# A change to a kernel

A Trainium2 kernel in raw Bass. Each change is traced through the code before it is run; then its result is given, and at the end why.

## The inputs

From the reference program:

~~~python
D_MODEL = 1024
BATCH = 1
SEQ = 128
DEPTH = 2
DEC_BATCH = 1
DEC_SEQ = 256
PAST_LEN = 128
GRID_W = 64
EPS = 1e-6
N_MOD = 6
POOL_GROUPS = 4
POOL_WINDOWS = (2, 4, 8, 16)
POOL_DIM = D_MODEL // 2
POOL_GROUP_DIM = POOL_DIM // POOL_GROUPS
ATT_HEADS = 4
ATT_QK_DIM = 64
ATT_V_DIM = 2 * ATT_QK_DIM
ATT_QK_TOTAL = ATT_HEADS * 2 * ATT_QK_DIM
ATT_DIM = ATT_HEADS * ATT_V_DIM
ROPE_BASE = 10000.0
Q_BLOCK = 128
SSD_DIM = D_MODEL // 2
SSD_HEAD_DIM = 64
SSD_HEADS = SSD_DIM // SSD_HEAD_DIM
SSD_GROUPS = 2
SSD_STATE = 128
SSD_CONV_W = 3
SSD_CHUNK = 128
SSD_XBC_DIM = SSD_DIM + 2 * SSD_GROUPS * SSD_STATE
MIX_DIM = POOL_DIM + ATT_DIM + SSD_DIM
IN_SIZES = (POOL_DIM, ATT_QK_TOTAL, ATT_QK_TOTAL, ATT_DIM, SSD_DIM, SSD_XBC_DIM, 2 * SSD_HEADS)
IN_DIM = sum(IN_SIZES)
FFN_DIM = ((8 * D_MODEL // 3 + 127) // 128) * 128
FFN_CONV_W = 3
kernel_name = 'hybrid_flow_prefix_trunk'
~~~

The reference program's inputs, by name, type and shape:

~~~text
x_prompt: float32 [1, 128, 1024]
x_sample: float32 [1, 256, 1024]
c: float32 [1, 1024]
cache_attn_k: float32 [1, 2, 128, 4, 2, 64]
cache_attn_v: float32 [1, 2, 128, 4, 128]
state_ssd: float32 [1, 2, 2, 8, 64, 128]
c_ctx: float32 [1024]
w_mod: float32 [2, 1024, 6144]
b_mod: float32 [2, 6144]
norm1_g: float32 [2, 1024]
w_in: float32 [2, 1024, 3600]
pool_w: float32 [2, 4, 128, 128]
pool_scale: float32 [2, 512]
att_lambda: float32 [2, 4, 64]
att_subln_g: float32 [2, 128]
ssd_conv_w: float32 [2, 3, 1024]
ssd_conv_b: float32 [2, 1024]
ssd_dt_bias: float32 [2, 2, 8]
ssd_A_log: float32 [2, 2, 8]
ssd_D: float32 [2, 8]
ssd_norm_g: float32 [2, 512]
w_gate: float32 [2, 1024, 3072]
b_gate: float32 [2, 3072]
w_branch: float32 [2, 1536, 1024]
w_out: float32 [2, 1024, 1024]
norm2_g: float32 [2, 1024]
ffn_w_up: float32 [2, 1024, 5632]
ffn_conv_w: float32 [2, 3, 5632]
ffn_conv_b: float32 [2, 5632]
ffn_w_down: float32 [2, 2816, 1024]
final_norm_g: float32 [1024]
~~~

## The kernel

This version passes the check below. Parts that the changes do not touch are left out, as marked.

~~~python
from contextlib import ExitStack
import numpy as np
import concourse.bass as bass
from concourse import mybir
F32 = mybir.dt.float32
F32R = mybir.dt.float32r
ALU = mybir.AluOpType
ACT = mybir.ActivationFunctionType
AX = mybir.AxisListType
P = 128
D = 1024
KT = D // P
# ... lines 13 to 18 left out
T = CTX0 + SEQ
# ... lines 20 to 22 left out
HEADS = 4
QK = 64
SCALE = QK ** -0.5
# ... lines 26 to 31 left out
FT = FFN // P
NEG = -1e30
XBC, UU, QQ, KK, VV, ZZ, GATE, BRANCH, OUT, UP, DOWN = (
# ... lines 35 to 41 left out
BANKS = 4
LN_EXP = "natural_log_exp_and_others"
DOWN_CUTS = ((0, 8), (8, 15), (15, FT))
UNITS = ([(XBC, j, 0) for j in range(8)] + [(UU, j, 0) for j in range(4)] + [(QQ, j, 0) for j in range(4)]
# ... lines 46 to 49 left out
NU = len(UNITS)
U_OF = {u: i for i, u in enumerate(UNITS)}
AHEAD = 3
NRAW, NMOD, NHL = 4, 2, 3
JOINT = 3
MODT = 6 * KT
# ... lines 56 to 60 left out
MIX0 = U_OF[(ZZ, 0, 0)]
UU0, BRANCH0, OUT0 = U_OF[(UU, 0, 0)], U_OF[(BRANCH, 0, 0)], U_OF[(OUT, 0, 0)]
POOL_LO = frozenset(range(AHEAD, AHEAD + 8))
# ... lines 64 to 76 stand in the diff
def lo_number(n):
    return LO_NUMBER[n]
def done_after(u):
# ... lines 80 to 87 left out
def mod_places():
    tiles = [(l, m) for l in range(DEPTH) for m in range(MODT)][MOD_HEAD:]
    units = [(0, u) for u in FRONT] + [(0, u) for u in LATE]
    units += [(0, UP0 + 3 * i + 2) for i in range(14)] + [(0, DOWN0 + i) for i in range(22)]
    units += [(1, MIX0 - 12 + i) for i in range(12)] + [(1, UP0 + 5 * i + 4) for i in range(MODT - MOD_G2)]
# ... lines 93 to 97 left out
MODS = [(l, u) for l in range(DEPTH) for u in range(NU) if mod_after(l, u)]
MOD_NO = {lu: i for i, lu in enumerate(MODS)}
MOD_LEAD = 4
def stream_order():
    order = []
    for n in range(DEPTH * NU + MOD_LEAD):
        if n < DEPTH * NU:
            order.append((n // NU, "w", n % NU))
        l, u = divmod(n - MOD_LEAD, NU)
        if n >= MOD_LEAD and (l, u) in MOD_NO:
# ... lines 108 to 112 left out
for _u, (_k, _j, _c) in enumerate(UNITS):
    COLS[_u] = P * (DOWN_CUTS[_c][1] - DOWN_CUTS[_c][0]) if _k == DOWN else P * KT
PAR = {}
_at = 0
for _name, _n in (("n2g", KT), ("pscale", 4), ("subg", 1), ("li", 1), ("oml", 1),
                  ("cw", 24), ("cb", 8), ("ssdg", 4), ("ssdD", 4), ("bgate", 24), ("fw", 6 * FT), ("fb", 2 * FT),
                  ("dtb", 16), ("alog", 16), ("lam", 4 * QK), ("wdt", KT * 16), ("plw", 4 * P)):
    PAR[_name] = (_at, _n)
    _at += _n
NPAR = _at
# ... lines 123 to 134 stand in the diff
NCONV = 8 + 2 * FT
M_DT, M_DTT, M_SM, M_PW, M_ATT, M_SSD, M_N2 = 1, 2, 3, 4, 8, 12, 14
S_TASKS = ((0, 0), (1, 1), (2, 0), (2, 1))
# ... lines 138 to 142 left out
SLOT_SPLIT = U_OF[(GATE, 23, 0)] - MIX0
# ... lines 144 to 146 left out
def count(l, per, i):
    return l * per + i + 1
class Steps:
    def __init__(self, eng, sem):
        self.eng, self.sem, self.n = eng, sem, 0
    def then(self, ins):
        ins.then_inc(self.sem, 1)
        self.n += 1
        self.eng.wait_ge(self.sem, self.n)
def tables():
    t = np.zeros((P, NTAB), np.float32)
    def put(name, a):
        at, n = TAB[name]
        t[:, at:at + n] = a
    i, j = np.arange(P)[:, None], np.arange(P)[None, :]
    put("ident", i == j)
    put("ones", 1.0)
    put("le", i <= j)
# ... lines 165 to 189 left out
    put("eps", EPS)
    put("sel", np.arange(P)[:, None] % 32 == np.arange(2)[None, :])
    return t
def build(nc, wstream, whead, par, bias, tab, xs, xp, cvec, cvec_rows, kc, vc, st0, fng, y, newk, newv, news):
    ctx = ExitStack()
    with ctx:
        def sb(name, shape, dt=F32, where=ctx):
            return where.enter_context(nc.sbuf_tensor(name, shape, dt))
        def sem(name):
            return ctx.enter_context(nc.semaphore(name))
# ... lines 200 to 206 left out
        with ExitStack() as a:
            gates = sb("gates", [P, 24, T], where=a)
            xbc = sb("xbc", [P, 8, T], where=a)
            zz = sb("zz", [P, 4, T], where=a)
            ut = sb("ut", [P, 4, UW], where=a)
            ot = sb("ot", [P, HEADS, T], where=a)
        with ExitStack() as a:
            sb("under_gates", [P, 24, T], where=a)
            osh = sb("osh", [P, 4, T], F32R, where=a)
            osl = sb("osl", [P, 4, T], F32R, where=a)
        with ExitStack() as a:
            ah = sb("ah", [P, FT, T], F32R, where=a)
            al = sb("al", [P, FT, T], F32R, where=a)
# ... lines 220 to 228 stand in the diff
        with ExitStack() as a:
            qt = sb("qt", [P, HEADS, T], where=a)
            kt_ = sb("kt", [P, HEADS, PAST + T], where=a)
            vv = sb("vv", [P, 4, 4 * P], where=a)
            pr = sb("pr", [P, 2, 2, PAST + LAT], where=a)
            at_ = sb("at", [P, 2, PAST + LAT], where=a)
        with ExitStack() as a:
            xt = sb("xt", [P, NCH, 4 * P], where=a)
            bg = sb("bg", [P, NCH, 4 * P], where=a)
            hst = sb("hst", [P, 4, 4 * P], where=a)
            xw = sb("xw", [P, 4 * P], where=a)
            with ExitStack() as b:
                rst = sb("rst", [P, 4, T], where=b)
            ee = sb("ee", [P, 2, 4 * P], where=a)
            eb = sb("eb", [P, 2, 4 * P], where=a)
        with ExitStack() as a:
            junk_ffn = sb("junk_ffn", [P, 2, D], where=a)
            sq0 = sb("sq0", [P, KT, T], where=a)
            cpad = sb("cpad", [P, KT, 32], where=a)
            part = sb("part", [P, 2 * P], where=a)
            crow = sb("crow", [P, 2, D], where=a)
        with ExitStack() as a:
            mh = sb("mh", [P, KT, T], F32R, where=a)
            ml = sb("ml", [P, KT, T], F32R, where=a)
        sb("mixer_region", [P, 2 * HEADS * T + HEADS * PAST + 16 * P + 6 * (PAST + LAT)])
# ... lines 254 to 262 left out
        macc = sb("macc", [P, MODT, 2])
# ... lines 264 to 283 left out
        sm = sb("sm", [P, 144])
        nac = sb("nac", [P, 48])
        ede = sb("ede", [P, 96])
# ... lines 287 to 300 stand in the diff
            return prm[:, at:at + n]
        def tab_(name):
            at, n = TAB[name]
            return tb[:, at:at + n]
        ident, ones, le, ge, gt, lt = (tab_(n) for n in ("ident", "ones", "le", "ge", "gt", "lt"))
        tri, neg = (le, ge), (tab_("negf"), tab_("negb"))
        cos, sin = tab_("cos"), tab_("sin")
        edge = tab_("edge").rearrange("p (g s k) -> p g s k", g=4, s=2)
        cs_in = sem("cs_in")
# ... lines 310 to 315 stand in the diff
        head_done = sem("head_done")
        scale_ready = sem("scale_ready")
        fg_in = sem("fg_in")
        par_in = sem("par_in")
        cache_in = sem("cache_in")
        state_in = sem("state_in")
        raw_in = [sem(f"raw_in{i}") for i in range(NRAW)]
        mod_in = [sem(f"mod_in{i}") for i in range(NMOD)]
# ... lines 324 to 327 left out
        mod_used = sem("mod_used")
        crow_in = sem("crow_in")
        crow_tanh = sem("crow_tanh")
        crow_ready = sem("crow_ready")
# ... lines 332 to 334 left out
        mod_read = sem("mod_read")
# ... lines 336 to 344 left out
        h_lo = sem("h_lo")
# ... lines 346 to 357 left out
        op_done = sem("op_done")
        qk_in = sem("qk_in")
        qk_done = sem("qk_done")
# ... lines 361 to 403 left out
        dve_step = sem("dve_step")
        act_step = sem("act_step")
        pool_step = sem("pool_step")
        SP_N1, SP_OP, SP_OT, SP_Z, SP_MG, SP_N2, SP_FF = 0, 8, 12, 16, 20, 28, 36
        NSPLIT = SP_FF + FT
# ... lines 409 to 417 left out
        def group_done(eng, l, g):
            eng.wait_ge(unit_used, count(l, NU, closing_unit(g)))
# ... lines 420 to 425 left out
        def misc_read(eng, l, i):
# ... lines 427 to 434 left out
            elif i < M_ATT:
                eng.wait_ge(op_done, count(l, 4, i - M_PW))
            elif i < M_SSD:
                eng.wait_ge(att_ss, count(l, HEADS, i - M_ATT))
# ... lines 439 to 442 left out
        def _(sp):
            sp.dma_start(cs[:, :], cvec).then_inc(cs_in, 16)
            sp.dma_start(bm[:, :], bias).then_inc(cs_in, 16)
            sp.dma_start(tb[:, 0:TAB_FIRST], tab[:, 0:TAB_FIRST]).then_inc(ones_in, 16)
            def load_head(j):
                sp.dma_start(head[:, 2 * j:2 * j + 2, :], whead[j].rearrange("p (a c) -> p a c", a=2)) \
                    .then_inc(head_in[j], 16)
# ... lines 450 to 454 left out
            for i, (l, kind, u) in enumerate(STREAM):
                if i == JOINT:
                    for j in range(KT // 2, KT):
                        load_head(j)
                    sp.dma_start(tb[:, TAB_FIRST:NTAB], tab[:, TAB_FIRST:NTAB]).then_inc(tab_in, 16)
                if kind == "w":
                    if l or u >= NRAW:
                        wait_lo(sp, l * NU + u - NRAW)
                    sp.dma_start(raw[:, raw_slot(u), 0:COLS[u]], wstream[i, :, 0:COLS[u]]) \
                        .then_inc(raw_in[raw_slot(u)], 16)
                else:
                    n = MOD_NO[l, u]
                    if n >= NMOD:
                        sp.wait_ge(mod_used, n - NMOD + 1)
                    sp.dma_start(rawm[:, n % NMOD, :], wstream[i, :, :]).then_inc(mod_in[n % NMOD], 16)
        @block.gpsimd
        def _(pool):
            step = Steps(pool, pool_step)
            nc.gpsimd.memset(x[:, :, LAT:CTX0], 0.0).then_inc(zeroed, 1)
            nc.gpsimd.memset(cv[:, :, :], 0.0).then_inc(zeroed, 1)
            nc.gpsimd.memset(cpad[:, :, :], 0.0).then_inc(zeroed, 1)
# ... lines 476 to 487 left out
            def lo(l, u):
                pool.wait_ge(hi_done, count(l, NU, u))
                s, n = (l * NU + u) % NHL, COLS[u]
                nc.gpsimd.tensor_tensor(wl[:, s, 0:n], raw[:, raw_slot(u), 0:n], wh[:, s, 0:n].bitcast(F32),
                                        ALU.subtract).then_inc(pool_lo_done, 1)
            def clear_pads(l):
                if l:
                    group_done(pool, l - 1, NG - 1)
                else:
                    pool.wait_ge(head_done, KT // 2)
# ... lines 498 to 501 left out
            def pooling(l, j):
# ... lines 503 to 506 left out
                step.then(nc.gpsimd.tensor_tensor(tmp[0][:, 1:UW], ut[:, j, 0:UW - 1], ut[:, j, 1:UW], ALU.add))
                lo, cur = 1, 0
                for i in range(j):
                    s = 1 << i
                    lo += s
                    hi = UW - (lo - 1)
                    step.then(nc.gpsimd.tensor_tensor(tmp[1 - cur][:, lo:hi], tmp[cur][:, lo - s:hi - s],
                                                      tmp[cur][:, lo + s:hi + s], ALU.add))
# ... lines 515 to 517 left out
                for (a, b), u0 in zip(SEGS, (ULAT, UCTX)):
                    n = b - a
                    step.then(nc.gpsimd.tensor_scalar(out[:, a:b], win[:, u0:u0 + n], 1.0 / WINDOWS[j], None, ALU.mult))
                    nc.gpsimd.tensor_tensor(out[:, a:a + PADL], win[:, u0:u0 + PADL], edge[:, j, 0, :], ALU.mult)
                    step.then(nc.gpsimd.tensor_tensor(out[:, b - PADL:b], win[:, u0 + n - PADL:u0 + n],
                                                      edge[:, j, 1, :], ALU.mult))
                    ins = nc.gpsimd.tensor_tensor(out[:, a:b], out[:, a:b], ut[:, j, u0:u0 + n], ALU.subtract)
                    if a == 0:
# ... lines 526 to 534 stand in the diff
                if l:
                    group_done(pool, l - 1, G_OF[(OUT, KT - 1)])
                else:
                    pool.wait_ge(h_lo, SP_N1 + KT)
                load_cache(l)
                for u in range(NU):
                    if u == UP0:
                        group_done(pool, l, G_OF[(OUT, KT - 1)])
                        pool.dma_start(crow[:, :, :], cvec_rows).then_inc(crow_in, 16)
                    if u + AHEAD in POOL_LO:
                        lo(l, u + AHEAD)
# ... lines 546 to 549 left out
                    if u == MIX0 + 8:
                        pool.wait_ge(qk_done, count(l, 2 * HEADS, 2 * HEADS - 1))
# ... lines 552 to 554 left out
                    if u == MIX0 + NATT + 2:
# ... lines 556 to 560 left out
                    if u in (MIX0 + SLOT_S + 2, MIX0 + SLOT_S + 3):
                        k = u - MIX0 - SLOT_S - 2
                        pool.wait_ge(st_done, count(l, 4, 2 + k))
                        pool.dma_start(news[l, k], end_state[k]).then_inc(st_out, 16)
                    if BRANCH0 + 5 <= u < BRANCH0 + 9:
                        for j in (2 * (u - BRANCH0 - 5), 2 * (u - BRANCH0 - 5) + 1):
# ... lines 567 to 574 stand in the diff
                            pool.wait_ge(misc_done, count(l, NMISC, 0))
                        sum_square(u - OUT0, KT * (2 * l + 1))
                    if u == DOWN0 + 2 and l + 1 < DEPTH:
                        pool.wait_ge(h_full, count(l, NFULL, NFULL - 1))
# ... lines 579 to 591 left out
        def _(pe):
            mm = nc.tensor.matmul
            def mean_squares(l, i, nth):
# ... lines 595 to 600 stand in the diff
                for j in (2 * p, 2 * p + 1):
                    pe.wait_ge(head_in[j], 16)
                for k in range(KT):
                    g = k % 4
                    last = mm(mix6[32 * g:32 * g + 32, 0:2 * P], cpad[:, k, :], head[:, 4 * p:4 * p + 3:2, P * k:P * k + P],
                              start=(k < 4), stop=(k >= 4))
# ... lines 607 to 614 stand in the diff
                last.then_inc(head_done, 1)
            def first_squares():
                for j in range(KT):
                    pe.wait_ge(sq_done, j + 1)
                    last = mm(mz, ones, sq0[:, j, :], start=(j == 0), stop=(j == KT - 1))
# ... lines 620 to 625 left out
            def three(out, sh, sl, mhi, mlo, start, stop):
                mm(out, sh, mhi, start=start, stop=False)
                mm(out, sh, mlo, start=False, stop=False)
                return mm(out, sl, mhi, start=False, stop=stop)
            def unit(l, u):
                kind, j, part = UNITS[u]
                s = (l * NU + u) % NHL
                wait_lo(pe, l * NU + u)
                def blk(b):
                    return wh[:, s, P * b:P * b + P], wl[:, s, P * b:P * b + P]
                def open_bank(g):
                    if g >= BANKS:
                        group_read(pe, l, g - BANKS)
                    return acc[g % BANKS]
# ... lines 640 to 649 left out
                elif kind == BRANCH:
                    b = j // KT
                    src = ((hh, hl, 0), (hh, hl, 4), (osh, osl, 0))[b]
                    for jj in range(2):
                        g = G_OF[(BRANCH, j + jj)]
                        bank = open_bank(g)
                        for k in range(4):
                            if jj == 0 and j % KT == 0:
                                pe.wait_ge(h_lo, count(l, NSPLIT, (SP_OP, SP_OT, SP_Z)[b] + k))
# ... lines 659 to 661 left out
                elif kind == DOWN:
                    g = G_OF[(DOWN, j)]
                    k0, k1 = DOWN_CUTS[part]
                    bank = open_bank(g) if part == 0 else acc[g % BANKS]
                    for k in range(k0, k1):
                        if j == 0:
                            pe.wait_ge(h_lo, count(l, NSPLIT, SP_FF + k))
                        w1, w2 = blk(k - k0)
                        last = three(bank[:, 0:T], w1, w2, ah[:, k, :], al[:, k, :], k == 0, k == FT - 1)
                else:
# ... lines 672 to 675 left out
                    for k in range(KT):
                        if first is not None:
                            pe.wait_ge(h_lo, count(l, NSPLIT, first + k))
                        w1, w2 = blk(k)
                        last = three(bank[:, 0:T], w1, w2, srch[:, k, :], srcl[:, k, :], k == 0, k == KT - 1)
                last.then_inc(unit_used, 1)
# ... lines 682 to 687 stand in the diff
                    if g >= BANKS:
                        group_read(pe, l, g - BANKS)
                    banks.append(acc[g % BANKS])
                def product(i, k):
                    s = (l * NU + u0 + i) % NHL
                    return three(banks[i][:, 0:T], wh[:, s, P * k:P * k + P], wl[:, s, P * k:P * k + P], hh[:, k, :],
                                 hl[:, k, :], k == 0, k == KT - 1)
                for k in range(KT - 2):
                    if l == 0 and u0 == 0 and k in (2, 4):
                        shift_pair(k // 2 + 1)
                        shift_sums(k // 2 + 1)
                    pe.wait_ge(h_lo, count(l, NSPLIT, split0 + k))
                    for i in range(JOINT):
                        product(i, k)
                pe.wait_ge(h_lo, count(l, NSPLIT, split0 + KT - 1))
# ... lines 703 to 712 left out
            def time_transposes(l):
                misc_turn(l, M_DTT)
                for c in range(NCH):
                    last = nc.tensor.transpose(mz[:, 16 * c:16 * c + 16], dtc[0:16, CHUNK0[c]:CHUNK0[c] + P],
                                               ident[0:16, 0:16])
                last.then_inc(misc_done, 1)
            def cumulative(l):
# ... lines 720 to 725 left out
                mm(mz[:, 4 * n:6 * n], ones, adt[:, :], start=True, stop=True).then_inc(misc_done, 1)
            def scores(l, i):
                h, t = divmod(i, NCH)
                nk, k0 = (PAST + LAT, 0) if t < 2 else (SEQ, PAST + CTX0)
                if t == 0:
                    pe.wait_ge(qk_done, count(l, 2 * HEADS, 2 * h + 1))
# ... lines 732 to 821 left out
            def mixers(l, s):
# ... lines 823 to 834 left out
                if SLOT_PW <= s < SLOT_PW + 4:
# ... lines 836 to 838 left out
                    mm(mz, prm_("plw", P * j, P), gates[:, 16 + j, :], start=True, stop=True).then_inc(misc_done, 1)
# ... lines 840 to 843 left out
                if SLOT_X <= s < SLOT_X + HEADS:
# ... lines 845 to 847 left out
                    mm(mz, ones, rst[:, h, :], start=True, stop=True).then_inc(misc_done, 1)
# ... lines 849 to 854 left out
                if SLOT_RMS <= s < SLOT_RMS + 2:
                    g = s - SLOT_RMS
                    misc_turn(l, M_SSD + g)
                    pe.wait_ge(zsq_done, l + 1)
                    mm(mz, ones, rst[:, 2 * g, :], start=True, stop=False)
# ... lines 860 to 865 stand in the diff
            shift_pair(1)
            shift_sums(1)
            for l in range(DEPTH):
                if l:
                    mean_squares(l, 0, 2 * l)
                for u in range(NU):
# ... lines 872 to 877 left out
                    if MIX0 <= u <= MIX0 + SLOT_RMS + 1:
                        mixers(l, u - MIX0)
            misc_turn(DEPTH, 0)
            pe.wait_ge(sq_sum, KT * 2 * DEPTH)
            mm(mz, ones, sqa[:, :], start=True, stop=True).then_inc(misc_done, 1)
        @block.scalar
        def _(act):
            af = nc.scalar.activation
            step = Steps(act, act_step)
            eps = tab_("eps")
            def hi(l, u):
                act.wait_ge(raw_in[raw_slot(u)], raw_value(l, u))
                if l * NU + u >= NHL:
                    act.wait_ge(unit_used, l * NU + u - NHL + 1)
                s, n = (l * NU + u) % NHL, COLS[u]
                af(wh[:, s, 0:n], raw[:, raw_slot(u), 0:n], ACT.Copy).then_inc(hi_done, 1)
            def inv_rms(l, i, n):
# ... lines 895 to 900 left out
                af(rs[:, :], rs[:, :], ACT.Exp, scale=-0.5).then_inc(rs_ready, 1)
            def high(l, full, dst, src):
                if full is not None:
                    act.wait_ge(h_full, count(l, NFULL, full))
                af(dst, src, ACT.Copy).then_inc(h_hi, 1)
            def ahead(l, u):
                n = l * NU + u + AHEAD
                if n < DEPTH * NU:
                    hi(n // NU, n % NU)
            def norm(l, nth, split0, scale, shift0):
                for j in range(KT):
# ... lines 912 to 919 left out
                    for v, (a0, a1) in enumerate(SEGS):
                        last = af(b[:, a0:a1], b[:, a0:a1], ACT.Identity, bias=mod[:, shift0 + j, v:v + 1],
                                  scale=scale[:, j, v:v + 1])
                    step.then(last)
                    high(l, None, hh[:, j, :], b)
            def shift_part(p):
                act.wait_ge(part_done, p + 1)
                if p:
                    act.wait_ge(head_done, p)
                af(part[:, :], mix6[:, 0:2 * P], ACT.Copy).then_inc(part_in, 1)
            def params(l):
                act.wait_ge(par_in, 16 * (l + 1))
                if l:
                    act.wait_ge(wdc_done, l)
                af(eal[:, :], prm_("alog", 0, 16), ACT.Exp)
                af(wdh[:, :], prm_("wdt", 0, KT * 16), ACT.Copy).then_inc(wd_hi, 1)
# ... lines 936 to 942 stand in the diff
                    af(junk[:, 0, :], rows[:, v, :], ACT.Tanh, scale=0.5).then_inc(crow_tanh, 1)
            def square(first, j, after):
                if after is not None:
                    act.wait_ge(x_new, after + 1)
                if j >= 2:
                    act.wait_ge(sq_sum, first + j - 1)
                af(th[:, j % 2, :], x[:, j, :], ACT.Square).then_inc(sq_done, 1)
            def evac(l, g):
                kind, j = GROUPS[g]
                bank = acc[g % BANKS]
                group_done(act, l, g)
                if kind in (XBC, UP):
# ... lines 955 to 958 left out
                    if kind == XBC and j < 2 or kind == UP and j < 2:
                        act.wait_ge(h_lo, count(l, NSPLIT, (SP_N1 if kind == XBC else SP_N2) + KT - 1))
                    elif kind == UP and b_ == 1:
                        act.wait_ge(h_lo, count(l, NSPLIT, SP_FF + j // 2 - 1))
                    else:
                        act.wait_ge(cv_out, count(l, 8 + FT, j - 2 if kind == XBC else 8 + j // 2 - 1))
                    af(cv[:, b_, :], bank[:, 0:T], ACT.Identity, bias=prm_(b, tile), scale=prm_(w, 3 * tile + 1)) \
                        .then_inc(cv_init, 1)
                elif kind == UU:
                    act.wait_ge(pads, l + 1)
                    af(ut[:, j, ULAT:ULAT + LAT], bank[:, 0:LAT], ACT.Copy)
                    af(ut[:, j, UCTX:UCTX + SEQ], bank[:, CTX0:T], ACT.Copy).then_inc(u_in, 1)
                elif kind in (QQ, KK):
                    dst = qt[:, j, :] if kind == QQ else kt_[:, j, PAST:PAST + T]
                    af(dst, bank[:, 0:T], ACT.Copy).then_inc(qk_in, 1)
                elif kind == VV:
                    af(vv[:, 1 + j, :], bank[:, :], ACT.Copy).then_inc(v_in, 1)
                elif kind == ZZ:
                    if j < 2:
                        act.wait_ge(cv_out, count(l, 8 + FT, 7))
                    else:
                        act.wait_ge(z_done, count(l, 4, j - 2))
                    af(th[:, j % 2, :], bank[:, 0:T], ACT.Tanh, scale=0.5).then_inc(z_tanh, 1)
# ... lines 982 to 987 stand in the diff
                n = j if kind == XBC else 8 + j
                if kind == XBC or kind == UP and j % 2 == 0:
                    act.wait_ge(cv_done, count(l, NCONV, n))
# ... lines 991 to 994 left out
            def probabilities(l, i):
# ... lines 996 to 1000 left out
                for m_, bank in enumerate((mix5, mix6)):
                    last = af(pr[:, i % 2, m_, 0:nk], bank[:, 0:nk], ACT.Exp, bias=nmb[:, i % 2, m_:m_ + 1],
                              scale=SCALE, accum_out=rsm[:, i % 2, m_:m_ + 1])
                last.then_inc(exp_done, 1)
            def mixers(l, s):
                if 2 <= s < NATT + 2:
# ... lines 1007 to 1011 left out
                    af(ot[:, h, CHUNK0[t]:CHUNK0[t] + P], mix5[:, 3 * P:4 * P], ACT.Copy).then_inc(o_done, 1)
                if 1 <= s < NATT + 1:
# ... lines 1014 to 1018 left out
                    af(at_[:, i % 2, 0:n], mix7[:, 0:n], ACT.Copy).then_inc(at_done, 1)
                if s < NATT:
                    probabilities(l, s)
                if s == 0:
                    act.wait_ge(misc_done, count(l, NMISC, M_DT))
                    af(dtc[0:16, :], mz[0:16, :], ACT.Copy).then_inc(dt_in, 1)
# ... lines 1025 to 1038 left out
                if SLOT_X <= s < SLOT_X + NCH:
# ... lines 1040 to 1042 left out
                    af(bg[:, c, :], mix6[:, :], ACT.Copy).then_inc(xt_in, 1)
                if SLOT_X <= s < SLOT_X + HEADS:
                    h = s - SLOT_X
                    act.wait_ge(misc_done, count(l, NMISC, M_ATT + h))
                    af(rst[:, h, :], mz, ACT.Copy).then_inc(att_ss, 1)
                    if h == HEADS - 1:
                        act.wait_ge(att_ss, count(l, HEADS, h))
                        act.preload_act_table_set(LN_EXP)
                        step.then(af(rst[:, :, :], rst[:, :, :], ACT.Ln, bias=eps, scale=1.0 / P))
                        af(rst[:, :, :], rst[:, :, :], ACT.Exp, scale=-0.5).then_inc(ors_done, 1)
                if SLOT_S + 2 <= s < SLOT_S + 4:
# ... lines 1054 to 1057 left out
                    af(end_state[k - 2], mix7[:, :], ACT.Copy).then_inc(st_done, 1)
                if scan_task(s) is not None:
# ... lines 1060 to 1062 left out
                    if y_ // 2 < 2:
                        if y_:
                            act.wait_ge(y_done, count(l, NY, y_ - 1))
                        for d, bank in enumerate((mix5, mix6)):
# ... lines 1067 to 1072 left out
                if SLOT_RMS <= s < SLOT_RMS + 2:
                    g = s - SLOT_RMS
                    act.wait_ge(misc_done, count(l, NMISC, M_SSD + g))
                    af(rst[:, 2 * g, :], mz, ACT.Copy).then_inc(z_ss, 1)
                    if g == 1:
                        act.preload_act_table_set(LN_EXP)
                        act.wait_ge(z_ss, count(l, 2, g))
                        for g_ in range(2):
                            step.then(af(rst[:, 2 * g_, :], rst[:, 2 * g_, :], ACT.Ln, bias=eps, scale=0.5 / P))
                            last = af(rst[:, 2 * g_, :], rst[:, 2 * g_, :], ACT.Exp, scale=-0.5)
# ... lines 1083 to 1089 stand in the diff
                af(sq0[:, j, :], x[:, j, :], ACT.Square).then_inc(sq_done, 1)
            act.preload_act_table_set(LN_EXP)
            act.wait_ge(ones_in, 16)
            for l in range(DEPTH):
                if l == 0:
                    shift_part(0)
                inv_rms(l, 0, D)
                if l == 0:
                    shift_part(1)
                    for u in range(AHEAD):
                        hi(l, u)
                norm(l, 0, SP_N1, sc1, 0)
# ... lines 1102 to 1104 left out
                for u in range(NU):
                    if u == UP0:
                        inv_rms(l, M_N2, D)
                        norm(l, 1, SP_N2, sc2, 3 * KT)
                        row_tanh(l + 2, crow, junk_ffn)
# ... lines 1110 to 1132 left out
                    if MIX0 <= u <= MIX0 + SLOT_RMS + 1:
                        s = u - MIX0
                        if s == SLOT_SPLIT:
                            group_done(act, l, G_OF[(GATE, 23)])
                            act.wait_ge(op_done, count(l, 4, 3))
# ... lines 1138 to 1152 left out
        def _(dve):
            ts, tt, stt = nc.vector.tensor_scalar, nc.vector.tensor_tensor, nc.vector.scalar_tensor_tensor
            step = Steps(dve, dve_step)
            def lo(l, u):
                if u in POOL_LO:
                    return
                dve.wait_ge(hi_done, count(l, NU, u))
                s, n = (l * NU + u) % NHL, COLS[u]
                tt(wl[:, s, 0:n], raw[:, raw_slot(u), 0:n], wh[:, s, 0:n].bitcast(F32), ALU.subtract).then_inc(lo_done, 1)
            def low(l, i, dst, src, high_):
                dve.wait_ge(h_hi, count(l, NSPLIT, i))
                tt(dst, src, high_.bitcast(F32), ALU.subtract).then_inc(h_lo, 1)
            def ahead(l, u):
                n = l * NU + u + AHEAD
                if n < DEPTH * NU:
                    lo(n // NU, n % NU)
            def norm(l, nth, split0):
                dve.wait_ge(rs_ready, 2 * l + nth + 1)
                for j in range(KT):
                    if j >= 2:
                        dve.wait_ge(h_lo, count(l, NSPLIT, split0 + j - 2))
# ... lines 1174 to 1177 left out
            def first_norm(p):
                for j in (2 * p, 2 * p + 1):
                    if p:
                        low(0, SP_N1 + j - 2, hl[:, j - 2, :], cv[:, j % 2, :], hh[:, j - 2, :])
                        dve.wait_ge(h_lo, count(0, NSPLIT, SP_N1 + j - 2))
                    else:
                        dve.wait_ge(rs_ready, 1)
# ... lines 1185 to 1191 stand in the diff
            def modulation(l, u):
                if (l, u) not in MOD_NO:
                    return
                n = MOD_NO[l, u]
                m = mod_after(l, u)[1]
                junk, rows = (junk_front, crow) if u < MIX0 else (junk_late, crow_late) if u < UP0 else (junk_ffn, crow)
                dve.wait_ge(mod_in[n % NMOD], 16 * (n // NMOD + 1))
                for v in range(2):
                    last = stt(out=junk[:, v, :], in0=rawm[:, n % NMOD, :], scalar=1.0, in1=rows[:, v, :], op0=ALU.mult,
                               op1=ALU.mult, accum_out=macc[:, m, v:v + 1])
                last.then_inc(mod_used, 1)
                dve.wait_ge(mod_used, n + 1)
            def summed(lb, t0, t1):
                at = MODT * lb
                step.then(stt(out=mod[:, t0:t1, :], in0=macc[:, t0:t1, :], scalar=0.5,
                              in1=bm[:, at + t0:at + t1].unsqueeze(2).to_broadcast([P, t1 - t0, 2]), op0=ALU.mult,
                              op1=ALU.add))
            def scale_of(dst, weight, t0, j0=0, j1=KT):
                step.then(ts(dst[:, j0:j1, :], mod[:, t0 + j0:t0 + j1, :], 1.0, None, ALU.add))
                return tt(dst[:, j0:j1, :], dst[:, j0:j1, :],
                          weight[:, j0:j1].unsqueeze(2).to_broadcast([P, j1 - j0, 2]), ALU.mult)
            def norm1_weight(l):
                at = DEPTH * MODT + l * KT
                return bm[:, at:at + KT]
            def scale_sums(p):
# ... lines 1217 to 1222 stand in the diff
                j0, j1 = 2 * p, 2 * p + 2
                summed(0, KT + j0, KT + j1)
                dve.wait_ge(head_done, p + 1)
                tt(mod[:, j0:j1, :], shift_bank[p][:, 0:4].rearrange("p (t v) -> p t v", v=2),
                   bm[:, j0:j1].unsqueeze(2).to_broadcast([P, 2, 2]), ALU.add).then_inc(mod_read, 1)
                scale_of(sc1, norm1_weight(0), KT, j0, j1).then_inc(scale_ready, 1)
            def params(l):
                dve.wait_ge(par_in, 16 * (l + 1))
                lp = prm_("lam", 0, 4 * QK).rearrange("p (a b d) -> p a b d", a=2, b=2)
                step.then(tt(lamt[:, :, :], lp[:, :, 0, :], lp[:, :, 1, :], ALU.mult))
# ... lines 1233 to 1237 left out
                step.then(tt(sg[:, :], prm_("subg"), prm_("oml"), ALU.mult))
# ... lines 1239 to 1241 left out
                stt(out=nlam[:, :], in0=lams[:, 3:4], scalar=lams[:, 2:3], in1=prm_("li"), op0=ALU.subtract,
                    op1=ALU.subtract).then_inc(par_ready, 1)
                dve.wait_ge(par_ready, l + 1)
            def taps(l, g):
# ... lines 1246 to 1250 left out
                bank = acc[g % BANKS]
# ... lines 1252 to 1270 left out
            def rotate(l, kind, j):
                b = gates[:, 14 + (kind == KK), 0:LAT]
                dst = qt[:, j, 0:LAT] if kind == QQ else kt_[:, j, PAST:PAST + LAT]
                dve.wait_ge(qk_in, count(l, 2 * HEADS, j + HEADS * (kind == KK)))
# ... lines 1275 to 1278 left out
                tt(dst, dst, b, ALU.add).then_inc(qk_done, 1)
            def branch(l, g):
# ... lines 1281 to 1287 left out
                if b == 2:
                    dve.wait_ge(gb_done, count(l, 24, j))
                    dve.wait_ge(mg_done, count(l, KT, jj))
                    if jj >= 2:
                        dve.wait_ge(h_hi, count(l, NSPLIT, SP_MG + jj - 2))
# ... lines 1293 to 1310 left out
            def softmax_mix(l, i):
# ... lines 1312 to 1317 left out
                stt(out=p0, in0=p0, scalar=rcp[:, 0:1], in1=p1, op0=ALU.mult, op1=ALU.add).then_inc(a_done, 1)
            def weighted(l, k):
# ... lines 1320 to 1324 left out
                tt(xw[:, :].rearrange("p (h q) -> p h q", h=SSD_H), xt[:, c, :].rearrange("p (h q) -> p h q", h=SSD_H),
                   w_.unsqueeze(2).to_broadcast([P, SSD_H, SSD_P]), ALU.mult).then_inc(xw_done, 1)
            def enter_state(l, k):
# ... lines 1328 to 1334 left out
                tt(hst[:, 2 + k, :], hst[:, 2 + k, :], mix7[:, :], ALU.add).then_inc(st_done, 1)
# ... lines 1336 to 1378 left out
            def mixers_a(l, s):
# ... lines 1380 to 1405 left out
                if SLOT_PW <= s < SLOT_PW + 4:
                    j = s - SLOT_PW
                    dve.wait_ge(misc_done, count(l, NMISC, M_PW + j))
                    ts(ut[:, j, 0:T], mz, prm_("pscale", j), None, ALU.mult).then_inc(op_done, 1)
# ... lines 1410 to 1416 left out
            def mixers_b(l, s):
# ... lines 1418 to 1429 left out
                if s == SLOT_X + HEADS:
                    dve.wait_ge(ors_done, l + 1)
                    for h in range(HEADS):
                        last = stt(out=ot[:, h, :], in0=ot[:, h, :], scalar=sg[:, 0:1], in1=rst[:, h, :], op0=ALU.mult,
# ... lines 1434 to 1440 left out
                if s == SLOT_RMS + 1:
                    dve.wait_ge(zrs_done, l + 1)
                    for i in range(4):
                        stt(out=zz[:, i, :], in0=zz[:, i, :], scalar=prm_("ssdg", i), in1=rst[:, 2 * (i // 2), :],
                            op0=ALU.mult, op1=ALU.mult).then_inc(zn_done, 1)
                    for i in range(4):
                        low(l, SP_Z + i, osl[:, i, :], zz[:, i, :], osh[:, i, :])
# ... lines 1448 to 1450 left out
            dve.wait_ge(cs_tanh, 1)
            dve.wait_ge(zeroed, 3)
            stt(out=cpad[:, :, 0:2], in0=cst[:, :].rearrange("p (k v) -> p k v", v=2), scalar=1.0,
# ... lines 1454 to 1464 stand in the diff
                    scale_pair(2)
                    first_norm(2)
                    scale_sums(3)
# ... lines 1468 to 1475 left out
                for u in range(NU):
                    if u == UP0:
                        norm(l, 1, SP_N2)
                        rows_silu(l + 2, crow, junk_ffn)
# ... lines 1480 to 1492 left out
                    if MIX0 <= u <= MIX0 + SLOT_RMS + 1:
# ... lines 1494 to 1635 left out
~~~

## The check

Each version is built for the chip and then run in the instruction-level simulator with its race detector on. The run must end, and the outputs must be finite and agree with the reference within bounds. A version can fail by a data race, a semaphore race, a deadlock, NaN or inf, wrong values, a read of memory that it has not written, or a refusal by the build. The simulator fills memory that was never written with NaN and refuses most reads of bytes that still belong to an earlier tile. The race detector takes semaphore waits and drains, with what follows from them, as order. Queue order serves between TensorE's matmuls and transposes, except in the row-tile case below; on another engine it does not order a compute instruction's write after an earlier compute instruction's read, whatever the distance. It also counts as data races, when nothing orders them, two engines on one PSUM bank and 32-partition quadrant, reads included; two matmuls from different row tiles of one tiling mode into one bank and quadrant; and two Pool instructions in which different Q7 cores both read or both write the same 16 partitions, the cores being counted from each operand's start partition. A wait on an engine's compute instruction covers its earlier compute instructions. Most reads of SBUF or PSUM bytes last written under another tensor's name are refused, padding included.

## Change 1, to the kernel above

~~~diff
--- before.py
+++ after.py
@@ -64,13 +64,13 @@
 LO_NUMBER = {}
 _n = [0, 0]
 for _u in range(DEPTH * NU):
-    _at = _u % NU in POOL_LO or _u < AHEAD
-    _n[_at] += 1
-    LO_NUMBER[_u] = _at, _n[_at]
+    _n[_u % NU in POOL_LO] += 1
+    LO_NUMBER[_u] = _u % NU in POOL_LO, _n[_u % NU in POOL_LO]
 FRONT = range(UU0, MIX0)
-LATE_ROWS = BRANCH0 + 9
-LATE = range(LATE_ROWS + 1, LATE_ROWS + 9)
-LATE_DONE = OUT0 + 6
+LATE_ROWS = MIX0 + 9
+LATE = range(LATE_ROWS, LATE_ROWS + 8)
+LATE_DONE = LATE[-1]
+LATE_TILE = 13
 def closing_unit(g):
     kind, j = GROUPS[g]
     return U_OF[{VV: (VV, 0, 3), BRANCH: (BRANCH, j - j % 2, 0), DOWN: (DOWN, j, 2)}.get(kind, (kind, j, 0))]
@@ -123,12 +123,12 @@
 NBIAS = DEPTH * (MODT + KT)
 TAB = {}
 _at = 0
-for _name, _n in (("ones", P), ("eps", 1), ("sel", 2), ("ident", P), ("le", P), ("ge", P), ("gt", P), ("lt", P),
+for _name, _n in (("ident", P), ("eps", 1), ("sel", 2), ("ones", P), ("le", P), ("ge", P), ("gt", P), ("lt", P),
                   ("negf", P), ("negb", P), ("cos", LAT), ("sin", LAT), ("edge", 64)):
     TAB[_name] = (_at, _n)
     _at += _n
 NTAB = _at
-TAB_FIRST = TAB["ident"][0]
+TAB_FIRST = TAB["le"][0]
 NATT = HEADS * NCH
 NY = NCH * SSD_G
 NMISC = 15
@@ -220,9 +220,9 @@
         with ExitStack() as a:
             junk_front = sb("junk_front", [P, 2, D], where=a)
         with ExitStack() as a:
-            sb("under_late", [P, 24 * T + 8 * T], where=a)
+            sb("under_late", [P, LATE_TILE * T], where=a)
+            junk_late = sb("junk_late", [P, 2, D], where=a)
             crow_late = sb("crow_late", [P, 2, D], where=a)
-            junk_late = sb("junk_late", [P, 2, D], where=a)
         with ExitStack() as a:
             head = sb("head", [P, MOD_HEAD, P * KT], where=a)
         sb("main_region", [P, 24 * T + 8 * T + 4 * T + 4 * UW + HEADS * T])
@@ -287,14 +287,16 @@
         wdc = sb("wdc", [P, 48])
         fg = sb("fg", [P, KT])
         bm = sb("bm", [P, NBIAS])
-        acc = [ctx.enter_context(nc.psum_tensor(f"acc{i}", [P, 512], F32)) for i in range(BANKS)]
+        acc_all = ctx.enter_context(nc.psum_tensor("acc", [P, BANKS, 512], F32))
+        acc = [acc_all[:, i, :] for i in range(BANKS)]
+        rows_ps = acc_all[:, :, :].rearrange("p (v i) c -> p v (i c)", v=2)
         misc = ctx.enter_context(nc.psum_tensor("misc", [P, 512], F32))
         mix5 = ctx.enter_context(nc.psum_tensor("mix5", [P, 512], F32))
         mix6 = ctx.enter_context(nc.psum_tensor("mix6", [P, 512], F32))
         mix7 = ctx.enter_context(nc.psum_tensor("mix7", [P, 512], F32))
         dtc = gates[:, 13, :]
         end_state = [b[:, :, :].rearrange("p a t -> p (a t)")[:, 0:4 * P] for b in (th, cv)]
-        shift_bank = (mix7, mix5, acc[3], mix7)
+        shift_bank = (mix7, mix5, mix7, mix5)
         mz = misc[:, 0:T]
         def prm_(name, i=0, n=1):
             at = PAR[name][0] + i
@@ -310,6 +312,7 @@
         x_in = sem("x_in")
         tab_in = sem("tab_in")
         ones_in = sem("ones_in")
+        rows_made = sem("rows_made")
         part_done = sem("part_done")
         part_in = sem("part_in")
         head_in = [sem(f"head_in{j}") for j in range(KT)]
@@ -526,9 +529,7 @@
                         step.then(ins)
                     else:
                         ins.then_inc(pooled, 1)
-            pool.dma_start(crow[:, :, :], cvec_rows).then_inc(crow_in, 16)
-            for u in range(AHEAD):
-                lo(0, u)
+            pool.wait_ge(head_done, 3)
             load_params(0)
             pool.dma_start(fg[:, :], fng).then_inc(fg_in, 16)
             for l in range(DEPTH):
@@ -567,8 +568,9 @@
                             pool.wait_ge(gb_done, count(l, 24, KT + j))
                             nc.gpsimd.tensor_tensor(gates[:, j, :], gates[:, j, :], gates[:, KT + j, :], ALU.add) \
                                 .then_inc(mg_done, 1)
-                    if (l, u) == (0, LATE_ROWS - 3):
-                        pool.wait_ge(h_lo, count(l, NSPLIT, SP_Z + 3))
+                    if (l, u) == (0, LATE_ROWS - 2):
+                        pool.wait_ge(qk_done, count(l, 2 * HEADS, 2 * HEADS - 1))
+                        pool.wait_ge(op_done, count(l, 4, 3))
                         pool.dma_start(crow_late[:, :, :], cvec_rows).then_inc(crow_in, 16)
                     if OUT0 <= u < UP0:
                         if u == OUT0:
@@ -595,6 +597,12 @@
                 misc_turn(l, i)
                 pe.wait_ge(sq_sum, KT * nth)
                 mm(mz, ones, sqa[:, :], start=True, stop=True).then_inc(misc_done, 1)
+            def conditioning_rows():
+                for v in range(2):
+                    for k in range(KT):
+                        last = mm(acc[2 * v + k // 4][:, P * (k % 4):P * (k % 4) + P],
+                                  cpad[:, k, v:v + 1].to_broadcast([P, P]), ident, start=True, stop=True)
+                    last.then_inc(rows_made, 1)
             def shift_pair(p):
                 if p:
                     pe.wait_ge(part_in, p)
@@ -607,8 +615,8 @@
                 last.then_inc(part_done, 1)
             def shift_sums(p):
                 pe.wait_ge(part_in, p + 1)
-                if p == 3:
-                    pe.wait_ge(mod_read, 1)
+                if p >= 2:
+                    pe.wait_ge(mod_read, p - 1)
                 for i in range(2):
                     last = mm(shift_bank[p][:, 2 * i:2 * i + 2], part[:, P * i:P * i + P], tab_("sel"),
                               start=True, stop=True)
@@ -682,6 +690,8 @@
             def joint(l, u0, split0):
                 kind = UNITS[u0][0]
                 banks = []
+                if l == 0 and u0 == 0:
+                    pe.wait_ge(crow_ready, 2)
                 for i in range(JOINT):
                     wait_lo(pe, l * NU + u0 + i)
                     g = G_OF[(kind, i)]
@@ -860,6 +870,7 @@
                     mm(mz, ones, rst[:, 2 * g + 1, :], start=False, stop=True).then_inc(misc_done, 1)
             pe.wait_ge(cs_ready, 1)
             pe.wait_ge(ones_in, 16)
+            conditioning_rows()
             shift_pair(0)
             first_squares()
             shift_sums(0)
@@ -936,7 +947,7 @@
                 act.wait_ge(lam_sum, l + 1)
                 af(lams[:, 2:4], lams[:, 0:2], ACT.Exp).then_inc(lam_exp, 1)
             def row_tanh(n, rows, junk):
-                act.wait_ge(crow_in, 16 * (n + 1))
+                act.wait_ge(crow_in, 16 * n)
                 for v in range(2):
                     if v:
                         act.wait_ge(crow_ready, 2 * n + v)
@@ -982,6 +993,8 @@
                 elif kind == GATE:
                     if j >= 16:
                         act.wait_ge(op_done, count(l, 4, 3))
+                    if l == 0 and j >= LATE_TILE:
+                        act.wait_ge(mod_used, MOD_NO[0, LATE[-1]] + 1)
                     af(gates[:, j, :], bank[:, 0:T], ACT.Tanh, bias=bgh[:, j:j + 1], scale=0.5).then_inc(g_done, 1)
             def conv_silu(l, g):
                 kind, j = GROUPS[g]
@@ -1083,7 +1096,9 @@
                         last.then_inc(zrs_done, 1)
             act.wait_ge(cs_half, 1)
             af(cst[:, :], csh[:, :], ACT.Tanh).then_inc(cs_tanh, 1)
-            row_tanh(0, crow, junk_ffn)
+            for v in range(2):
+                act.wait_ge(rows_made, v + 1)
+                af(crow[:, v, :], rows_ps[:, v, :], ACT.Copy, scale=2.0).then_inc(crow_ready, 1)
             act.wait_ge(x_in, 32)
             act.wait_ge(zeroed, 3)
             for j in range(KT):
@@ -1185,7 +1200,7 @@
                     tt(cv[:, j % 2, :], x[:, j, :], rs[:, :], ALU.mult).then_inc(h_full, 1)
             def rows_silu(n, rows, junk):
                 for v in range(2):
-                    dve.wait_ge(crow_tanh, 2 * n + v + 1)
+                    dve.wait_ge(crow_tanh, 2 * n + v - 1)
                     stt(out=rows[:, v, :], in0=junk[:, 0, :], scalar=1.0, in1=rows[:, v, :], op0=ALU.add,
                         op1=ALU.mult).then_inc(crow_ready, 1)
                 dve.wait_ge(crow_ready, 2 * n + 2)
@@ -1217,6 +1232,7 @@
                 for j in (2 * p, 2 * p + 1):
                     dve.wait_ge(head_in[j], 16)
                     for v in range(2):
+                        dve.wait_ge(crow_ready, v + 1)
                         step.then(stt(out=junk_ffn[:, v, :], in0=head[:, 2 * j + 1, :], scalar=1.0, in1=crow[:, v, :],
                                       op0=ALU.mult, op1=ALU.mult, accum_out=macc[:, KT + j, v:v + 1]))
             def scale_pair(p):
@@ -1454,11 +1470,12 @@
                 in1=csh[:, :].rearrange("p (k v) -> p k v", v=2), op0=ALU.add, op1=ALU.mult).then_inc(cs_ready, 1)
             for l in range(DEPTH):
                 if l == 0:
-                    rows_silu(0, crow, junk_ffn)
                     scale_sums(0)
                     scale_sums(1)
                     scale_pair(0)
                     first_norm(0)
+                    for u in range(AHEAD):
+                        lo(l, u)
                     scale_pair(1)
                     first_norm(1)
                     scale_sums(2)
~~~

### Trace

1. The diff, in order.
 - `LO_NUMBER`: units 0..2 move from the Pool count to the DVE count. `LATE_ROWS`, `LATE`, `LATE_DONE` move to MIX0+9, MIX0+9..16 and MIX0+16; `LATE_TILE = 13`.
 - `TAB`: `ident` and `ones` swap places; the first table DMA now ends at `le`.
 - `under_late` shrinks to 13·T; `junk_late` now precedes `crow_late`.
 - The four acc banks become one PSUM tensor with views, plus `rows_ps`; `shift_bank` loses acc[3].
 - New semaphore `rows_made`.
 - Pool: the first `crow` DMA and three `lo` calls go; a wait on `head_done` 3 enters.
 - Pool: the `crow_late` DMA moves to MIX0+7 with waits on `qk_done` and `op_done`.
 - PE: `conditioning_rows`, new `mod_read` waits, and a `crow_ready` wait in `joint`.
 - ACT: `crow_in` threshold 16n, a GATE wait, and copies that make `crow`.
 - DVE: `crow_tanh` threshold, `crow_ready` waits, and the three `lo` calls.

2. Value of the new rows. The stationary operand is `cpad[:, k, v:v+1].to_broadcast([P, P])`, the moving one is `ident`. The product is out[m,n] = sum_p cpad[p,k,v]·ident[p,n] = cpad[n,k,v], the same in every partition m. `cpad` is (tanh+1)·`csh`. By its name and the `cs_half` wait, `csh` is half of c, so `cpad` is silu(c). The old `crow` was (tanh(c/2)+1)·c = 2·silu(c); `scale=2.0` gives the same, and `summed` still multiplies by 0.5. For k=5, v=1 the target is acc[3], columns 128..255, which is `rows_ps[:,1,640:768]`, feature 5·128+n. That needs `cvec` packed by blocks of 128; the packing line is not printed, but `shift_pair` contracts `cpad[:,k,:]` with columns P·k of the head, which uses the same blocks.

3. Legality. A step of 0 on the free dimension of the stationary operand leaves dim 0 stepping one partition. Each output is 128 fp32 columns in one bank. Four `start=True` products share a bank; the PSUM page of the Trainium skill says `first_mm` clears bits and not data, so earlier columns survive, since none is accumulated again. The ACT read covers 1024 fp32 over two banks, and the Trainium skill's page on advanced details allows one instruction to read several PSUM banks. Total PSUM remains 8 banks.

4. Inputs of those matmuls. `pe.wait_ge(cs_ready, 1)` covers `cpad`. `ident` occupies columns 0..127, then eps, sel, ones; `TAB_FIRST` is 259, so `ones_in` 16 covers all four. `le` and later come under `tab_in`. No early read of `tab_in` data is introduced.

5. Banks. `rows_made` 1 follows v=0 in acc 0 and 1; ACT reads those while PE writes acc 2 and 3. `rows_made` 2 follows the rest. The next PE write to acc is in `joint`, behind `pe.wait_ge(crow_ready, 2)`, which ACT's second copy meets. Before it, shift sums use mix7 and mix5 and shift pairs use mix6. No bank conflict.

6. Shift banks. p=0 mix7, p=1 mix5, p=2 mix7 after `mod_read` 1 (scale_pair(0) read mix7), p=3 mix5 after `mod_read` 2 (scale_pair(1) read mix5). Can this stall? shift_sums(3) runs at k=4 of `joint`; k=0 and 1 already need h_lo from first_norm(1), which follows scale_pair(1). No cycle. Mixer writes to mix5 come after PE waited for all eight first-norm h_lo values, and those lie behind scale_pair(3).

7. `crow_ready`. ACT makes 1 and 2. `rows_silu` with n=1 makes 3 and 4, after DVE itself waited for 2 in `scale_sums`. So wait 1 or 2 cannot be met by a DVE increment. `row_tanh(1)` waits `crow_in` 16, and for v=1 `crow_ready` 3; n=2 waits 32, n=3 waits 48. The DMAs are crow_late, crow, crow: 16, 32, 48. `crow_tanh` for n=1 is 2n+v-1 = 1, 2; for n=3 it is 5, 6. All agree.

8. The moved `lo`. Units 0,1,2 get DVE counts 1,2,3; units 3..10 get Pool counts 1..8. DVE runs `lo(0,0..2)` after first_norm(0), then `ahead` skips 3..10 and resumes at 11. Pool's first is `lo(0,3)` at u=0. Does DVE wait in a circle? `hi` needs ACT past shift_part(1): part_done 2 and head_done 1. PE reaches both with shift_sums(0) and shift_pair(1), needing neither scale_pair(1) nor a `lo`. Closed.

9. Pool's `head_done` 3 is shift_sums(2), inside `joint` at k=2. It needs units 0..2 low (DVE), h_lo 2 and mod_read 1. Parameters are loaded afterwards. ACT calls `norm` before the omitted lines, and DVE's printed opening uses `bm`, not `prm`. No printed wait on `par_in` precedes.

10. The new late region. T is 384 (three chunks of 128). `junk_late` takes floats 4992..7039, gates tiles 13 to 18; `crow_late` takes 7040..9087, tiles 18 to 23. Earlier tenants within `gates`: tile 13 is `dtc`, 14 and 15 are the rotate scratch, 16..19 the pooled results, perhaps others Pool scratch. Is each dead? Rotate ends with `qk_done`, all eight waited. PE reads 16+j before the misc result that `op_done` consumes, and `op_done` 3 is waited. The `dtc` transpose is misc turn 2, before turns 4..7, so PE's in-order completion covers it. Pool's writes precede `pooled`, which PE's pooled product needs. The DMA follows both waits; ACT's `junk_late` write follows `crow_in` 16, DVE's follows `crow_tanh`. The chain reaches every writer.

11. The later tenant. Tiles 0..12 end at float 4991, clear of it. For j>=13 ACT waits `mod_used` for MIX0+16. With four ZZ units first, GATE 13 is unit MIX0+17. DVE's modulation at MIX0+16 needs the stream tile issued after weight MIX0+20, whose raw slot needs only unit MIX0+16 low, made at MIX0+13. No circle.

12. Can Pool's wait on `op_done` 3 at MIX0+7 block its own supply? It needs the poolings issued earlier and SLOT_PW+3 reachable before ACT stalls in `row_tanh` at MIX0+9. SLOT_PW and the pooling slots are left out. Turns 4..7 come directly after turns 1..3, which begin at slot 0, so an early slot fits; it is not proved. POOL_LO ends at unit 10, so no weight waits on Pool here.

13. `LATE` now begins at `LATE_ROWS` itself, and `LATE_DONE` equals its last unit. That needs the row build ahead of `modulation` in the loop and the sum after it. Those lines are left out. The printed UP0 branch builds rows at the top of the loop, which suits the first half. Nothing printed contradicts the second.

14. Weighing. Values, banks, counts and region lifetimes all close on printed lines. The riskiest new access is `junk_late` over `dtc` and the pooled tiles, closed by `pool.wait_ge(op_done, count(l, 4, 3))` with the `crow_in` wait. What remains are the hidden slot numbers (hang) and loop order (stale rows or sums). The forecast is a pass.

Verdict before the run: it passes the check (chance of passing: 77 in 100).

### Result

The version passed the check. It also gave the right result on a Trainium2 chip.

## Why change 1 passed

A near version failed with a data race:

~~~text
PsumBankConflict: PSUM bank conflict (core 0): Activation READ(acc) and the earlier DVE READ(acc) both use PSUM bank 0, partitions 0-31, and nothing orders them: the earlier instruction is DVE instruction #5 and engine Activation is only synchronized with DVE instructions through #2.
[cut]
~~~

From that version to this one (the hunks that bear on the fault; 5 others are left out):

~~~diff
--- before.py
+++ after.py
@@ -695,6 +692,5 @@
                 banks = []
                 if l == 0 and u0 == 0:
-                    pe.wait_ge(crow_ready, 1)
-                    pe.wait_ge(rows_used, 1)
+                    pe.wait_ge(crow_ready, 2)
                 for i in range(JOINT):
                     wait_lo(pe, l * NU + u0 + i)
@@ -1101,4 +1097,7 @@
             act.wait_ge(cs_half, 1)
             af(cst[:, :], csh[:, :], ACT.Tanh).then_inc(cs_tanh, 1)
+            for v in range(2):
+                act.wait_ge(rows_made, v + 1)
+                af(crow[:, v, :], rows_ps[:, v, :], ACT.Copy, scale=2.0).then_inc(crow_ready, 1)
             act.wait_ge(x_in, 32)
             act.wait_ge(zeroed, 3)
@@ -1110,8 +1109,4 @@
                 if l == 0:
                     shift_part(0)
-                    act.wait_ge(rows_made, 2)
-                    for i in range(4):
-                        last = af(crow[:, i // 2, 4 * P * (i % 2):4 * P * (i % 2) + 4 * P], acc[i][:, :], ACT.Copy, scale=2.0)
-                    last.then_inc(crow_ready, 1)
                 inv_rms(l, 0, D)
                 if l == 0:
@@ -1234,17 +1229,9 @@
                 at = DEPTH * MODT + l * KT
                 return bm[:, at:at + KT]
-            def first_sums():
-                for j in range(SUMS_PSUM):
-                    dve.wait_ge(head_in[j], 16)
-                    for v in range(2):
-                        dve.wait_ge(rows_made, v + 1)
-                        step.then(stt(out=junk_ffn[:, v, :], in0=head[:, 2 * j + 1, :], scalar=2.0, in1=rows_ps[:, v, :],
-                                      op0=ALU.mult, op1=ALU.mult, accum_out=macc[:, KT + j, v:v + 1]))
-                nc.vector.tensor_copy(rows_read[:, :], macc[:, KT, 0:1]).then_inc(rows_used, 1)
-                dve.wait_ge(crow_ready, 1)
             def scale_sums(p):
                 for j in (2 * p, 2 * p + 1):
                     dve.wait_ge(head_in[j], 16)
                     for v in range(2):
+                        dve.wait_ge(crow_ready, v + 1)
                         step.then(stt(out=junk_ffn[:, v, :], in0=head[:, 2 * j + 1, :], scalar=1.0, in1=crow[:, v, :],
                                       op0=ALU.mult, op1=ALU.mult, accum_out=macc[:, KT + j, v:v + 1]))
@@ -1484,5 +1471,6 @@
             for l in range(DEPTH):
                 if l == 0:
-                    first_sums()
+                    scale_sums(0)
+                    scale_sums(1)
                     scale_pair(0)
                     first_norm(0)
~~~

The place most easily broken is the PSUM that `conditioning_rows` fills. Three engines could meet there: PE writes, ACT copies out, and DVE needs the same rows for its sums.

In this version ACT alone reads the rows from those banks: `af(crow[:, v, :], rows_ps[:, v, :], ACT.Copy, scale=2.0)`, each copy behind `act.wait_ge(rows_made, v + 1)`. DVE takes the SBUF copy, `in1=crow[:, v, :]`, after `dve.wait_ge(crow_ready, v + 1)`. PE reuses the banks in `joint` only after `pe.wait_ge(crow_ready, 2)`. PE's v=1 matmuls go to acc 2 and 3 while ACT's first copy reads acc 0 and 1.

The near version let DVE read PSUM itself in `first_sums` (`in1=rows_ps[:, v, :]`), while ACT copied `acc[i][:, :]` behind `act.wait_ge(rows_made, 2)`, a wait on PE and not on those reads. Both engines were ordered after PE, and nothing ordered them against each other. The message names Activation and DVE, both reading `acc`, bank 0. DVE instruction #5 is likely a `first_sums` read.

The check's statement counts two engines on one bank and quadrant as a race, reads included. The Trainium skill's PSUM page measures a ScalarE read with a VectorE read raising `PSUM_COLLISION`, mostly with wrong data. No chip run of the near version is shown.

The trace in hindsight. The forecast was right. Step 5 decided it, with ACT's copies closed by `pe.wait_ge(crow_ready, 2)`. It did not state that DVE does not read the rows from `acc`; step 7 only touches that.

Step 14 is false in "region lifetimes all close on printed lines": step 10 used "T is 384 (three chunks of 128)", but `CTX0` and `LAT` are left out, and the memset of `x[:, :, LAT:CTX0]` suggests a gap. It also guessed at "perhaps others Pool scratch". The same sentence of step 14 is false for the values: step 2 took the meaning of `csh` from its name and says that the packing line of `cvec` is not printed.

Steps 11 to 13 rested on the hidden unit order, slots and loop order. The pass settles for the simulator that no hang or race arises there and that the outputs agree; the chip's right result supports the values.

To carry over. When a matmul result in PSUM gains a second consumer engine, check that the two readers are ordered against each other per bank and quadrant, or that one copies to SBUF and the other reads the copy behind its semaphore.
